# A change to a kernel

A Trainium2 kernel in raw Bass. Each change is traced through the code before it is run; then its result is given, and at the end why.

## The inputs

From the reference program:

~~~python
D_MODEL = 1024
BATCH = 1
SEQ = 256
DEPTH = 2
N_MIXERS = 2
RET_QK_DIM = 256
RET_HEADS = D_MODEL // RET_QK_DIM
RET_V_DIM = 2 * RET_QK_DIM
RET_QK = RET_HEADS * RET_QK_DIM
RET_V = RET_HEADS * RET_V_DIM
RET_CHUNK = 128
ROPE_BASE = 10000.0
DILATED_PAIRS = ((128, 1), (512, 4), (2048, 16))
ATT_GROUPS = 3
ATT_HEAD_DIM = 64
ATT_HEADS = D_MODEL // ATT_HEAD_DIM
ATT_GROUP_W = ATT_HEADS * ATT_HEAD_DIM
BAND_BLOCK = 128
NUM_BUCKETS = 32
MAX_DISTANCE = 2048
D_FF = ((8 * D_MODEL + 3 * 256 - 1) // (3 * 256)) * 256
DEEPNORM_ALPHA = (2 * DEPTH) ** 0.25
DEEPNORM_BETA = (8 * DEPTH) ** -0.25
LN_EPS = 1e-5
GN_EPS = 1e-5
D_MIX = D_MODEL
ATT_HEADS_2 = 8
ATT_HD = 64
D_ATT = ATT_HEADS_2 * ATT_HD
D_CONV = 256
CONV_GROUPS = 4
CONV_K = 31
D_RNN = 256
RNN_BLOCKS = 4
RNN_BD = D_RNN // RNN_BLOCKS
RNN_CONV_K = 4
RG_C = 8.0
Q_BLOCK = 128
EPS = 1e-6
Q0, Q1 = 0, D_ATT
K0, K1 = Q1, Q1 + D_ATT
V0, V1 = K1, K1 + D_ATT
F0, F1 = V1, V1 + ATT_HEADS_2
R0, R1 = C1, C1 + D_RNN
def setup_inputs(seed=0):
    out = dict(first_inputs(seed))
    for name, value in second_inputs(seed + 1).items():
        if name != "x":
            out[name + "_2"] = value
    return out
def setup_inputs(seed=0):
    import zlib
    import numpy as np
    out = dict(_drawn_inputs(seed))
    spreads = {}
    factors = {'rel_bias': 2.99,
     'norm1_g_2': 4.299,
     'conv_dw_b_2': 11.632,
     'conv_ln_g_2': 42.876,
     'conv_ln_b_2': 44.051,
     'rg_conv_b_2': 2.8,
     'rg_b_r_2': 24.07,
     'rg_b_i_2': 8.0,
     'norm2_g_2': 29.693,
     'final_g_2': 35.296}
    for name, (base, spread) in spreads.items():
        noise = np.random.default_rng([zlib.crc32(name.encode()), seed]).standard_normal(out[name].shape)
        drawn = base * np.exp(spread * noise) if base else spread * noise
        out[name] = __import__('jax').numpy.asarray(drawn.astype(out[name].dtype))
    for name, factor in factors.items():
        out[name] = (out[name] * factor).astype(out[name].dtype)
    return out
~~~

## The kernel

This version passes the check below. Parts that the changes do not touch are left out, as marked.

~~~python
from contextlib import ExitStack
import numpy as np
import concourse.bass as bass
from concourse import mybir
F32 = mybir.dt.float32
F32R = mybir.dt.float32r
U32 = mybir.dt.uint32
ACT = mybir.ActivationFunctionType
ALU = mybir.AluOpType
AX = mybir.AxisListType.X
P = 128
T = 256
D = 1024
DB = D // P
# ... lines 15 to 36 left out
RET_V, RET_QK, RET_G, RET_O = 16, 16, 32, 48
FFN_TILES = 6 * FU
ATT_TILES = 80
B2_TILES = 21 + 8 + 16 + 128 + 128
U_PICK, U_FREE = 56, 62
U_STEPS, U_LATE = 64, 66
START = {"ret": 0, "ffn0": 64, "att": 64 + FFN_TILES, "ffn1": 64 + FFN_TILES + ATT_TILES}
START["b0"] = START["ffn1"] + FFN_TILES
START["b1"] = START["b0"] + B2_TILES
TILES = START["b1"] + B2_TILES
EV = {"ret": 0, "ffn0": 32, "att": 32 + 4 * FU, "ffn1": 32 + 4 * FU + 48}
EV["b0"] = EV["ffn1"] + 4 * FU
# ... lines 49 to 52 left out
PAIR = {"ret": 0, "ffn0": 8, "ffn1": 8 + FU, "b0": 8 + 2 * FU, "b1": 8 + 2 * FU + 64}
# ... lines 54 to 62 left out
def build(nc, stream, x_in, consts, ret_c, att_c, vecs, rg_w, keys, scratch, out):
    with ExitStack() as ctx:
        def sb(name, cols, dt=F32):
            return ctx.enter_context(nc.sbuf_tensor(name, [P, *cols], dt))
        def sem(name):
            return ctx.enter_context(nc.semaphore(name))
        arena = sb("arena", [32768])
        xr = sb("xr", [NC_T, D])
# ... lines 71 to 102 left out
        zc, squares = ar(0, NC_T, D), ar(2048, D)
        ln_rows = ar(3072, 2, D)
# ... lines 105 to 110 left out
        norm_rows = nc.dram_tensor("norm_rows", (104, P), F32, kind="Internal").ap()
# ... lines 112 to 117 left out
        aq, ak, av = ar(8192, 24, T), ar(14336, 24, T), ar(20480, NC_T, G3 * D)
# ... lines 119 to 140 left out
        bd = ar(21632, 2, 2, P)
# ... lines 142 to 144 left out
        pq, pk = ar(8192, 16, T), ar(12288, 2, H2, P)
# ... lines 146 to 153 left out
        at_cand = pick_part(1152 + 4 * CANDS, 3, 2, 16)
        hot_out = [t[:, 0:2, :].rearrange("p h (a b) -> p h a b", a=16) for t in (mh, ml)]
        hot = [t.bitcast(F32) for t in hot_out]
        ee, ge = pick_part(0, 2, NC_T * H2, 16), pick_part(512, NC_T * H2, 16)
        tv, tf, ti = pick_part(768, 2, 2, 16), pick_part(832, 2, 2, 16), pick_part(896, 2, 2, 16).bitcast(U32)
        sv, ci = pick_part(960, 2, 16), pick_part(992, 2, 16).bitcast(U32)
        cr, crf = pick_part(1024, 2, 2, 16).bitcast(U32), pick_part(1088, 2, 2, 16)
        ci_cr = pick_part(992, 3, 2, 16).bitcast(U32)
        gd = pick_part(2176, 2, NC_T * H2)
        e1T, e2T, gT = (pickT[:, m, :] for m in range(3))
        oh = [t.rearrange("p a (b n) -> p (a b) n", b=2) for t in (mh, ml)]
        gated = [pick_part(512 * n, 4, P) for n in range(3)]
        raw_hid = [pick_part(1536 + T * n, T) for n in range(2)]
        hid = ar(0, NK, T)
        o_rows = ar(8192, NC_T, D)
        raw_ready = [sem(f"raw_ready{i}") for i in range(4)]
        w_hi, w_lo, mm_done, evac = sem("w_hi"), sem("w_lo"), sem("mm_done"), sem("evac")
        m_hi, m_lo = sem("m_hi"), sem("m_lo")
        const_in, vec_in, x_in_s, retc_in, attc_in = sem("const_in"), sem("vectors_in"), sem("x_in"), sem("retc_in"), sem("attc_in")
        x_turned, x_hi, x_lo = sem("x_turned"), sem("x_hi"), sem("x_lo")
        v_rows = [sem(f"value_rows{c}") for c in range(NC_T)]
        dve_step, act_step = sem("dve_step"), sem("act_step")
        n_acc0, n_row, n_mu, n_zc, n_std, n_by, n_turned, n_hi, n_lo, n_up = (
            sem(f"norm_{s}") for s in "first_chunk residual mean centred std diagonal turned "
            "hi lo updated".split())
        rows_in_vec, rows_copied, rows_stored, ln_in = (
            sem(f"norm_rows_{s}") for s in "turned copied stored loaded".split())
        rope_mm, rope_done = sem("rope_mm"), sem("rope_done")
        r_s, r_sd, r_y, r_yg, r_sq, r_var, r_std, r_out = (
            sem(f"ret_{s}") for s in "scores decayed y gated squares var std out".split())
        f_mid = sem("ffn_mid")
        silu_done, q_scaled = sem("silu_of_sums_done"), sem("att_queries_scaled")
        b_vec, b_vecc, b_store = sem("bias_vec"), sem("bias_vec_copied"), sem("bias_stored")
        b_in = [sem(f"bias_in{n}") for n in range(4)]
        a_shared, a_s1 = sem("att_scores_bank_shared"), sem("att_scores1")
        a_s, a_b, a_m1, a_m, a_e, a_p, a_t, a_tc, a_o, a_oc, a_hi, a_lo = (
            sem(f"att_{s}") for s in "scores biased max1 max exp probs turned turned_copied out out_copied hi lo".split())
        z_done, cum_done = sem("forget_z"), sem("forget_cum")
        z_abs, z_ln = sem("forget_abs"), sem("forget_ln")
        cv_y, cv_mean, cv_cen, cv_sq, cv_var, cv_std, cv_n, cv_o = (
            sem(f"conv_{s}") for s in "y mean centred squares var std normed out".split())
        bd_in, xc_done, rg_mm, rg_sig, rg_la, rg_exp, rg_m2, rg_mult, rg_o = (
            sem(s) for s in "bd_in rnn_x rnn_mm rnn_sigmoid rnn_log_a rnn_exp rnn_m2 rnn_mult rnn_out".split())
        sp_abs, sp_exp = sem("rate_abs"), sem("rate_exp")
        mask_in, rows_in = sem("mask_rounded"), sem("head_rows_in")
        cv_hi, cv_lo, rg_hi, rg_lo = sem("conv_hi"), sem("conv_lo"), sem("rnn_hi"), sem("rnn_lo")
        k_in, p_s, p_sc, pick_step, p_exp, p_e, p_t, p_tc = (
            sem(s) for s in "keys_in peer_scores peer_scores_copied peer_pick_step peer_exp "
            "peer_picked peer_turned peer_turned_copied".split())
        g_hot, g_gated = sem("peer_onehots"), sem("peer_gated_rows")
        g_mm, g_mul = sem("peer_gates"), sem("peer_weighted")
        g_put, g_late = sem("peer_gates_put"), sem("peer_late_weighted")
        o_ready, o_stored = sem("out_ready"), sem("out_stored")
        block = ctx.enter_context(nc.Block())
        NORMS = [("ln", "acc", V_LNG, V_LNB), ("ln", "acc", V_LNG + 8, V_LNB + 8),
                 ("ln", "acc", V_LNG + 16, V_LNB + 16), ("ln", "acc", V_LNG + 24, V_LNB + 24),
                 ("rms", None, V_N1, None), ("rms", "acc", V_N2, None),
                 ("rms", "acc", V_N1 + 8, None), ("rms", "acc", V_N2 + 8, None),
                 ("rms", "acc", V_FIN, None)]
        split_before = [8 * sum(j not in (3, 8) for j in range(k)) for k in range(10)]
        ln_before = [sum(m == "ln" for m, *_ in NORMS[:k]) for k in range(10)]
        acc_before = [sum(src == "acc" for _, src, _, _ in NORMS[:k]) for k in range(10)]
        row_before = [2 * sum(src is not None for _, src, _, _ in NORMS[:k]) for k in range(10)]
        def acc_tiles(k):
            return [START["ffn0"], START["att"], START["ffn1"], START["b0"], 0,
                    START["b0"] + 29, START["b1"], START["b1"] + 29, TILES][k]
        @block.sync
        def _(sp):
            def load(slot, g):
                sp.dma_start(raw[:, slot, :], stream[bass.ds(g, 1), :, :].rearrange("a p n -> p (a n)")) \
                    .then_inc(raw_ready[slot], 16)
            def rows_behind(b):
                n = b - START["att"]
                if 14 <= n < 30 and (n - 14) % 4 < 3:
                    h, g = divmod((n - 14) // 4 * 3 + (n - 14) % 4, 3)
                elif 37 <= n < 73:
                    h, g = 4 + (n - 37) // 3, (n - 37) % 3
                else:
                    return
                if h == 0 and g == 0:
                    sp.wait_ge(b_store, 16)
                    sp.wait_ge(n_up, 4)
                if h >= 4:
                    sp.wait_ge(a_b, h - 3)
                sp.dma_start(bs[:, h % 4, g, :], bass.AP(
                    scratch.tensor, (g * AH + h) * 384, [[1, P], [1, T]])).then_inc(b_in[h % 4], 16)
            def one_by_one(first, sources):
                for b, g in enumerate(sources, first):
                    sp.wait_ge(mm_done, b - 3)
                    load(b % 4, g)
                    rows_behind(b)
            def in_order(first, end):
                a, z = (first + 3) // 4, end // 4
                one_by_one(first, range(first, 4 * a))
                with sp.Fori(a, z) as i:
                    for s in range(4):
                        sp.wait_ge(mm_done, i * 4 + (s - 3))
                        load(s, i * 4 + s)
                one_by_one(4 * z, range(4 * z, end))
            def in_parts(first, parts):
                for b, (g, part) in enumerate(parts, first):
                    if b >= 4:
                        sp.wait_ge(mm_done, b - 3)
                    elif b == 2:
                        sp.wait_ge(x_in_s, 16)
                    sp.dma_start(raw[:, b % 4, :].rearrange("p (m n) -> p m n", m=4),
                                 stream[bass.ds(g, 4), :, 2 * P * part:2 * P * (part + 1)].rearrange("m p n -> p m n")) \
                        .then_inc(raw_ready[b % 4], 16)
                    rows_behind(b)
            def value_parts(g, count):
                return [(g + j // 4 * 4, j % 4) for j in range(count)]
            def out_parts(g, order):
                return [(g + 4 * h, part) for part in order for h in range(2)]
            in_parts(0, value_parts(RET_V, 16))
            one_by_one(RET_QK, range(16))
            in_order(RET_G, START["att"])
            def att_pair(p):
                return [START["att"] + 24 * (i % 2) + 8 * (i // 2) + p for i in range(6)]
            one_by_one(START["att"], att_pair(0))
            in_parts(START["att"] + 6, value_parts(START["att"] + 48, 24))
            for p in range(1, DB):
                one_by_one(START["att"] + 24 + 6 * p, att_pair(p))
            in_parts(START["att"] + 72, [(START["att"] + 72 + 4 * h, part) for part, h in ATT_OUT])
            in_order(START["ffn1"], START["b0"])
            for name, end in (("b0", START["b1"]), ("b1", TILES)):
                g = START[name]
                one_by_one(g, [g + j for j in B_FIRST])
                in_parts(g + 7, value_parts(g + B_VALUES, 4))
                one_by_one(g + 11, [g + j for j in B_REST])
                in_parts(g + 21, out_parts(g + 21, B_PARTS))
                in_order(g + 29, end)
        @block.gpsimd
        def _(pool):
            pool.dma_start(xr[:, :, :], x_in.rearrange("(c p) d -> p c d", p=P)).then_inc(x_in_s, 16)
# ... lines 288 to 304 stand in the diff
            pool.wait_ge(n_up, 4)
# ... lines 306 to 317 stand in the diff
                pool.wait_ge(o_ready, c + 1)
                pool.dma_start(out[c * P:(c + 1) * P, :], o_rows[:, c, :]).then_inc(o_stored, 16)
            pool.wait_ge(o_stored, 32)
        @block.scalar
        def _(act):
            A = nc.scalar.activation
            steps = [0]
            def link(ins):
                steps[0] = steps[0] + 1
                ins.then_inc(act_step, 1)
                act.wait_ge(act_step, steps[0])
            def hi(b, i=None, body=0):
                if i is None and b >= TILES:
                    return
                n = 0 if i is None else i
                act.wait_ge(raw_ready[b % 4], 16 * (b // 4 + 1) + n * (4 * body))
                if b >= 4:
                    act.wait_ge(mm_done, (b - 3) + n * body)
                A(wh[b % 4][:, :, :], raw[:, b % 4, :].rearrange("p (a b) -> p a b", a=DB), ACT.Copy) \
                    .then_inc(w_hi, 1)
            def evacuate(g, e, dst, func=ACT.Copy, i=None, body=0, ebody=0, scale=1.0, bias=None,
                         src=None, rows=P, back=False):
                n = 0 if i is None else i
                act.wait_ge(mm_done, g + 1 + n * body)
                src = ps_t[0:rows, e % 2, 0:T] if src is None else src
                if back:
                    src = src.rearrange("p (c t) -> p c t", c=NC_T)[:, :, ::-1]
                    dst = dst.rearrange("p (c t) -> p c t", c=NC_T)
                kw = {} if bias is None else {"bias": bias}
                A(dst, src, func, scale=scale, **kw).then_inc(evac, 1)
            def run(g0, e0, count, dst, **kw):
                func = kw.get("func", ACT.Copy)
                with act.Fori(0, count // 4) as i:
                    if func != ACT.Copy:
                        A(unused, ones[:, 0:1], func)
                    for j in range(4):
                        hi(g0 + j + 2, i, 4)
                        evacuate(g0 + j, e0 + j, dst(i * 4 + j), i=i, body=4, **kw)
            def silu_of_sum(e, n, dst, i=None, body=0):
                act.wait_ge(evac, e + 1 + (0 if i is None else i * body))
                A(dst, sums[:, n % 2, :], ACT.Silu).then_inc(silu_done, 1)
            def values(g0, n0, count, dst):
                for m in range(count):
                    hi(g0 + m + 2)
                    if m % 4 == 3:
                        n = m // 4
                        act.wait_ge(mm_done, g0 + m + 1)
                        A(dst[:, 0, 512 * n:512 * (n + 1)], ps_a[:, 2 * ((n0 + n) % 2), :], ACT.Copy) \
                            .then_inc(v_rows[0], 1)
            def one(ap, n):
                return ap[:, bass.ds(n, 1), :].rearrange("p a b -> p (a b)")
            def pair_hi(src, u, i=None, step=0, tile=0, body=0):
                n = 0 if i is None else i
                if tile:
                    act.wait_ge(mm_done, tile + n * body)
                s = 2 * (u % 2)
                A(mh[:, s:s + 2, :], src, ACT.Copy).then_inc(m_hi, 1)
            def norm(k, nxt=None):
# ... lines 376 to 378 left out
                for c in range(NC_T):
                    if kind == "ln":
                        act.wait_ge(n_mu, 2 * ln_before[k] + c + 1)
                    elif source is None:
                        act.wait_ge(n_up, 2 * ln_before[k - 1] + c + 1)
# ... lines 384 to 387 left out
                    A(nst[:, c, 3:4], nst[:, c, 2:3], ACT.Sqrt, bias=vec[:, eps:eps + 1], scale=1.0 / D) \
                        .then_inc(n_std, 1)
                    if nxt is not None:
# ... lines 391 to 409 left out
            for m in range(16):
                hi(m + 2)
                if m % 4 == 3:
                    h = m // 4
                    v = vt[:, 0, RV * h:RV * (h + 1)]
                    act.wait_ge(mm_done, m + 1)
# ... lines 416 to 431 left out
            for n in range(16):
                hi(RET_G + n + 2)
# ... lines 434 to 450 left out
            norm(0, START["ffn0"])
            def ffn(k):
                name = f"ffn{k}"
                g0, e0, u0 = START[name], EV[name], PAIR[name]
# ... lines 455 to 459 left out
                def pair(u, tile, i=None):
                    n = 0 if i is None else i
# ... lines 462 to 474 left out
            norm(1, START["att"])
            g0, e0 = START["att"], EV["att"]
# ... lines 477 to 551 left out
            norm(2, START["ffn1"])
            ffn(1)
            norm(3)
            norm(4, START["b0"])
            for k in range(2):
                g0, e0 = START[f"b{k}"], EV[f"b{k}"]
# ... lines 558 to 584 left out
                for p in range(27):
# ... lines 586 to 608 left out
                    elif p == 10:
                        act.wait_ge(mm_done, g0 + 11)
# ... lines 611 to 646 left out
                def keys_scored(j):
                    for c in range(NC_T):
                        act.wait_ge(p_s, 8 * k + 2 * j + c + 1)
                        A(sc[:, 8 * c + 2 * j:8 * c + 2 * j + 2, :, :],
                          ps_a[:, (2 * j + c) % 4, :].rearrange("p (a b c) -> p a b c", a=2, b=2), ACT.Copy) \
                            .then_inc(p_sc, 1)
# ... lines 653 to 665 left out
                act.wait_ge(pick_step, 8 * PICK_STEPS * (k + 1))
                A(ge, ge, ACT.Exp).then_inc(p_exp, 1)
# ... lines 668 to 670 left out
                act.wait_ge(p_t, k + 1)
                for c in range(NC_T):
                    A(pickT[:, 0:3, c * P:(c + 1) * P], ps_x[:, c, 0:384].rearrange("p (a b) -> p a b", a=3),
                      ACT.Copy).then_inc(p_tc, 1)
# ... lines 675 to 686 left out
                def late_hidden(n):
                    g, m, known = gu + U_FREE + n, U_FREE + n, min(4 * n, T)
                    act.wait_ge(mm_done, g + 1)
# ... lines 690 to 697 left out
                def put_gates(n):
                    first = U_FREE + n + 1
                    act.wait_ge(g_mm, U_STEPS * k + n + 1)
                    A(hid[:, first:NK, 4 * n:4 * n + 4],
                      ps_a[:, n % 4, :].rearrange("p (t m) -> p m t", t=4)[:, first:NK, :], ACT.Copy).then_inc(g_put, 1)
                act.wait_ge(p_tc, 2 * (k + 1))
# ... lines 704 to 717 left out
                with act.Fori(0, 31) as i:
                    for j in range(4):
                        hi(gv + j + 2, i, 4)
                        if j % 2:
                            u = j // 2 + 2
                            pair_hi(hid[:, bass.ds(i * 4 + 2 * u, 2), :], u0 + u, i, 2, gv + j + 1, 4)
                for j in range(124, 126):
                    hi(gv + j + 2)
                norm(6 + 2 * k, START["b1"] if k == 0 else None)
        @block.vector
        def _(dve):
            V = nc.vector
            steps = [0]
            def link(ins, wait=True):
                steps[0] = steps[0] + 1
                ins.then_inc(dve_step, 1)
                if wait:
                    dve.wait_ge(dve_step, steps[0])
            def lo(b, i=None, body=0):
                if i is None and b >= TILES:
                    return
                n = 0 if i is None else i
                dve.wait_ge(w_hi, b + 1 + n * body)
                V.tensor_tensor(wl[b % 4][:, :, :], raw[:, b % 4, :].rearrange("p (a b) -> p a b", a=DB),
                                wh[b % 4][:, :, :].bitcast(F32), ALU.subtract).then_inc(w_lo, 1)
            def sum_halves(g, e, dst, i=None, body=0):
                dve.wait_ge(mm_done, g + 1 + (0 if i is None else i * body))
                V.tensor_reduce(dst, ps_t[:, e % 2, :].rearrange("p (a t) -> p t a", a=2), AX, ALU.add).then_inc(evac, 1)
            def pair_lo(src, u, i=None, step=0):
                n = 0 if i is None else i
                dve.wait_ge(m_hi, u + 1 + n * step)
                s = 2 * (u % 2)
                V.tensor_tensor(ml[:, s:s + 2, :], src, mh[:, s:s + 2, :].bitcast(F32), ALU.subtract) \
                    .then_inc(m_lo, 1)
            def residual(k, c):
                ln = NORMS[k][0] == "ln"
                total = {"accum_out": nst[:, c, 0:1]} if ln else {}
                return V.scalar_tensor_tensor(out=xr_halves[:, c, :, :], in0=xr_halves[:, c, :, :],
                                              scalar=ALPHA if ln else 1.0, in1=acc_rows[:, c, :, :],
                                              op0=ALU.mult, op1=ALU.add, **total)
            def norm(k, nxt=None, first_sum=None):
                kind, source, gain, bias = NORMS[k]
                ln, split = kind == "ln", k not in (3, 8)
                def chunk_row(c):
                    if source == "acc":
                        if c == 0:
                            dve.wait_ge(n_acc0, acc_before[k] + 1)
                        else:
                            dve.wait_ge(mm_done, acc_tiles(k))
                        residual(k, c).then_inc(n_row, 1)
                    if ln:
                        dve.wait_ge(n_row, row_before[k] + c + 1)
# ... lines 770 to 776 stand in the diff
                def scaled(c):
                    dve.wait_ge(n_std, 2 * k + c + 1)
                    link(V.reciprocal(nst[:, c, 4:5], nst[:, c, 3:4]))
                    if split:
                        V.tensor_scalar(by_rstd[:, c, :], ident, nst[:, c, 4:5], None, ALU.mult).then_inc(n_by, 1)
                def updated(c):
                    V.scalar_tensor_tensor(out=xr[:, c, :], in0=zc[:, c, :], scalar=nst[:, c, 4:5],
                                           in1=ln_rows[:, 1, :], op0=ALU.mult, op1=ALU.add).then_inc(n_up, 1)
                chunk_row(0)
                if ln:
                    centred(0)
                chunk_row(1)
                scaled(0)
# ... lines 790 to 796 stand in the diff
                    centred(1)
                elif split:
                    lo(nxt)
                scaled(1)
                if k == 3:
                    updated(1)
                elif k == 8:
                    V.scalar_tensor_tensor(out=o_rows[:, 1, :], in0=xr[:, 1, :], scalar=nst[:, 1, 4:5],
                                           in1=ln_rows[:, 0, :], op0=ALU.mult, op1=ALU.mult).then_inc(o_ready, 1)
                if not split:
                    return
                lo(nxt if ln else nxt + 1)
                for b in range(DB):
                    dve.wait_ge(n_hi, split_before[k] + b + 1)
                    if ln:
                        V.scalar_tensor_tensor(out=xl[:, b, :], in0=zT[b], scalar=vec[:, bias + b:bias + b + 1],
                                               in1=xh[:, b, :].bitcast(F32), op0=ALU.add, op1=ALU.subtract) \
                            .then_inc(n_lo, 1)
                    else:
                        V.scalar_tensor_tensor(out=xl[:, b, :], in0=zT[b], scalar=vec[:, gain + b:gain + b + 1],
                                               in1=xh[:, b, :].bitcast(F32), op0=ALU.mult, op1=ALU.subtract) \
                            .then_inc(n_lo, 1)
                if ln:
                    lo(nxt + 1)
                    for c in range(NC_T):
                        lo(nxt + 2 + c)
                        updated(c)
                        if c == 0:
                            first_sum()
            lo(0)
            lo(1)
            dve.wait_ge(const_in, 16)
            dve.wait_ge(vec_in, 16)
            V.tensor_tensor(head_rows[:, :], ident[:, 0:H2], ident[:, 32:32 + H2], ALU.add).then_inc(rows_in, 1)
            lam = vec[:, V_LAM:V_LAM + 4]
            link(V.tensor_scalar(spw[:, 0, :], lam, -1.0, None, ALU.mult))
            V.tensor_tensor(spw[:, 1, :], spw[:, 0, :], lam, ALU.max).then_inc(sp_abs, 1)
            for g in range(4):
# ... lines 835 to 850 left out
            def values(g0, n0, count, dst):
                for m in range(count):
                    lo(g0 + m + 2)
                    if m % 4 == 3:
                        n = m // 4
                        dve.wait_ge(mm_done, g0 + m + 1)
                        V.tensor_copy(dst[:, 1, 512 * n:512 * (n + 1)], ps_a[:, 2 * ((n0 + n) % 2) + 1, :]) \
                            .then_inc(v_rows[1], 1)
            for m in range(16):
                lo(m + 2)
                if m % 4 == 3:
                    h = m // 4
                    v, bank = vt[:, 1, RV * h:RV * (h + 1)], ps_a[:, 2 * (h % 2) + 1, :]
                    dve.wait_ge(mm_done, m + 1)
# ... lines 865 to 902 left out
            for n in range(16):
                lo(RET_G + n + 2)
                if n >= 2:
                    dve.wait_ge(silu_done, n - 1)
                sum_halves(RET_G + n, 16 + n, sums[:, n % 2, :])
# ... lines 908 to 945 left out
            def a_sums(k, g, e, u, j, i=None):
                n = 0 if i is None else i
# ... lines 948 to 952 left out
            norm(0, START["ffn0"], lambda: a_sums(0, START["ffn0"], EV["ffn0"], 0, 0))
            def ffn(k):
                name = f"ffn{k}"
                g0, e0, u0 = START[name], EV[name], PAIR[name]
                silus = 16 + 2 * FU * k
                def mid(u, e, i=None):
                    n = 0 if i is None else i
# ... lines 960 to 981 left out
            g0, e0 = START["att"], EV["att"]
# ... lines 983 to 991 left out
            norm(1, START["att"], lambda: qk_sum(0, 0))
# ... lines 993 to 1065 left out
            norm(2, START["ffn1"], lambda: a_sums(1, START["ffn1"], EV["ffn1"], 0, 0))
            ffn(1)
            norm(3)
            norm(4, START["b0"])
            for k in range(2):
                g0, e0 = START[f"b{k}"], EV[f"b{k}"]
# ... lines 1072 to 1094 left out
                def taps(first, end, blocks=(0, 1)):
                    for t in range(first, end):
# ... lines 1097 to 1119 left out
                def mixed_lo(hi_done, lo_done, first):
                    dve.wait_ge(hi_done, k + 1)
                    b = slice(first, first + 2)
# ... lines 1123 to 1161 left out
                dve.wait_ge(mm_done, g0 + 11)
# ... lines 1163 to 1220 left out
                def count(ins):
                    pick[0] = pick[0] + 1
                    ins.then_inc(pick_step, 1)
                def so_far(i):
                    dve.wait_ge(pick_step, PICK_STEPS * (8 * k + i) + pick[0])
# ... lines 1226 to 1231 left out
                for i in range(8):
# ... lines 1233 to 1248 left out
                    first, second = slice(0, 8), slice(8, 16)
                    cur = sc[:, n:n + 2, :, :]
                    dve.wait_ge(p_sc, 8 * k + i + 1)
                    for a, s in sides:
                        count(V.max(tv[:, a, s, first], cur[:, a, s, :]))
                    so_far(i)
                    for a, s in sides[:3]:
                        key_at(a, s, first, cur)
                    tile()
                    key_at(1, 1, first, cur)
                    for a, s in sides:
                        count(V.match_replace(best[:, a, s, :], tv[:, a, s, first], cur[:, a, s, :], LOWEST))
# ... lines 1261 to 1275 left out
                    for a in range(2):
                        count(V.max(sv[:, a, first], cand[:, a, :]))
                    so_far(i)
                    count(V.tensor_copy(tf, ti))
                    for a in range(2):
                        count(V.max_index(ci[:, a, first], sv[:, a, first], cand[:, a, :]))
                    tile()
                    for a in range(2):
                        count(V.match_replace(cand2[:, a, :], sv[:, a, first], cand[:, a, :], LOWEST))
# ... lines 1285 to 1325 left out
                dve.wait_ge(p_exp, k + 1)
                link(V.tensor_reduce(gd[:, 0, :], ge, AX, ALU.add))
                link(V.reciprocal(gd[:, 1, :], gd[:, 0, :]))
                V.tensor_tensor(ge, ge, gd[:, 1, :].unsqueeze(2).to_broadcast([P, NC_T * H2, 16]), ALU.mult) \
                    .then_inc(p_e, 1)
                for j in range(U_PICK + 4, U_FREE + 2):
                    lo(gu + j)
                dve.wait_ge(p_tc, 2 * (k + 1))
# ... lines 1334 to 1367 left out
                with dve.Fori(0, 31) as i:
                    for j in range(4):
                        lo(gv + j + 2, i, 4)
                        if j % 2:
                            u = j // 2 + 2
                            pair_lo(hid[:, bass.ds(i * 4 + 2 * u, 2), :], u0 + u, i, 2)
                for j in range(124, 126):
                    lo(gv + j + 2)
                norm(6 + 2 * k, START["b1"] if k == 0 else None)
        @block.tensor
        def _(pe):
            M = nc.tensor.matmul
            def passes(out_ap, parts_l, parts_r, first=True, last=True, skip=False):
                (lh, ll), (rh, rl) = parts_l, parts_r
                M(out_ap, lh, rh, start=first, stop=False, skip_group_check=skip)
                M(out_ap, lh, rl, start=False, stop=False, skip_group_check=skip)
                return M(out_ap, ll, rh, start=False, stop=last, skip_group_check=skip)
            def wait_tile(b, i, body):
                pe.wait_ge(w_lo, b + 1 + (0 if i is None else i * body))
            def wait_free(e, i, ebody):
                if e >= 2:
                    pe.wait_ge(evac, e - 1 + (0 if i is None else i * ebody))
            def tile_a(b, e, i=None, body=0, ebody=0, norm=None):
                wait_tile(b, i, body)
                wait_free(e, i, ebody)
                for c in range(DB):
                    if norm is not None:
# ... lines 1395 to 1397 left out
                ins.then_inc(mm_done, 1)
            def tile_sums(b, e, i=None, body=0, ebody=0, norm=None):
# ... lines 1400 to 1402 left out
                for c in range(DB):
                    if norm is not None:
# ... lines 1405 to 1408 left out
                ins.then_inc(mm_done, 1)
            def tile_b(b, u, j, first=False, last=False, i=None, body=0, ustep=0):
                wait_tile(b, i, body)
                pe.wait_ge(m_lo, u + 1 + (0 if i is None else i * ustep))
                s = 2 * (u % 2) + j
                for c in range(NC_T):
                    t = slice(c * P, (c + 1) * P)
                    for h in range(2):
                        ins = passes(ps_a[:, 2 * c + h, :], (mh[:, s, t], ml[:, s, t]),
                                     (wh[b % 4][:, 4 * h:4 * h + 4, :].rearrange("p a b -> p (a b)"),
                                      wl[b % 4][:, 4 * h:4 * h + 4, :].rearrange("p a b -> p (a b)")),
                                     first, last, skip=True)
                ins.then_inc(mm_done, 1)
            def last_pair(b, u):
# ... lines 1423 to 1435 left out
                ins.then_inc(mm_done, 2)
            def out_part(b, first, h, part, mixed, wait_part):
                wait_tile(b, None, 0)
                wait_part(part)
                for kb in range(2):
                    high, low = mixed(2 * part + kb)
                    for c in range(NC_T):
                        t = slice(c * P, (c + 1) * P)
                        ins = passes(ps_a[:, 2 * c + h, :], (high[:, t], low[:, t]),
                                     (wh[b % 4][:, kb:DB:2, :], wl[b % 4][:, kb:DB:2, :]),
                                     first and kb == 0, False, skip=True)
                ins.then_inc(mm_done, 1)
            def last_parts(b, part, mixed, wait_part):
# ... lines 1449 to 1459 left out
                ins.then_inc(mm_done, 2)
# ... lines 1461 to 1464 left out
            def values(g0, n0, count):
                for m in range(count):
# ... lines 1467 to 1479 left out
                    ins.then_inc(mm_done, 1)
# ... lines 1481 to 1483 left out
            def norm(k):
                kind = NORMS[k][0]
                src = zc if kind == "ln" else xr
                for c in range(NC_T):
                    pe.wait_ge(n_by, split_before[k] // 4 + c + 1)
                    if kind == "ln":
                        pe.wait_ge(n_zc, 2 * ln_before[k] + c + 1)
# ... lines 1491 to 1551 left out
            for n in range(16):
                tile_sums(RET_G + n, 16 + n)
# ... lines 1554 to 1563 left out
            tile_b(RET_O, 0, 0, first=True)
# ... lines 1565 to 1574 left out
            def ffn(k):
                name = f"ffn{k}"
                g0, e0, u0 = START[name], EV[name], PAIR[name]
                for j in range(4):
                    tile_sums(g0 + j, e0 + j, norm=2 * k if j == 0 else None)
                for v in range(2):
# ... lines 1581 to 1583 left out
                    for j in range(2):
                        tile_b(b + 4 + j, u0 + v, j, first=(v == 0 and j == 0))
# ... lines 1586 to 1595 left out
            g0, e0 = START["att"], EV["att"]
# ... lines 1597 to 1653 left out
            def att_values(p):
                pe.wait_ge(a_tc, 6 * p + 6)
                for g in range(G3):
                    for s in range(2):
                        c0 = g * D + (2 * p + s) * HD
                        M(ps[64 * s:64 * s + HD, 7, T:2 * T], av[:, 0, c0:c0 + HD],
                          turned_at[s][:, g * T:(g + 1) * T], start=(g == 0), stop=False, skip_group_check=True)
                for g in range(G3):
                    for s in range(2):
                        c0, o = g * D + (2 * p + s) * HD, 768 + g * P
# ... lines 1664 to 1671 left out
            def att_out(j):
                part, h = ATT_OUT[j]
                out_part(g0 + 72 + j, part == 0, h, part, att_mixed, att_part)
            for p in range(1, DB):
                for i in range(6):
                    tile_sums(g0 + 24 + 6 * p + i, e0 + 6 * p + i)
                    if i == 0:
                        if p > 1:
                            att_turn(2 * p - 3)
                        att_scores1(p - 1)
                    elif i == 1 and p > 1:
                        att_values(p - 2)
                    elif i == 2:
                        att_scores0(p - 1)
                    elif i == 5:
                        att_turn(2 * p - 2)
            att_out(0)
            att_turn(13)
            pe.wait_ge(evac, e0 + 48)
            att_scores1(7)
            att_out(1)
            att_values(6)
            att_scores0(7)
            att_out(2)
            pe.wait_ge(a_m, AH)
            pe.wait_ge(a_tc, 3 * AH - 6)
            att_out(3)
            att_turn(14)
            att_out(4)
            att_turn(15)
            att_out(5)
            att_values(7)
            last_parts(g0 + 78, 3, att_mixed, att_part)
            norm(2)
            ffn(1)
            norm(4)
            for k in range(2):
                g0, e0 = START[f"b{k}"], EV[f"b{k}"]
# ... lines 1710 to 1716 stand in the diff
                    ins.then_inc(rg_mm, 1)
                def att2_scores(j):
                    if j:
                        pe.wait_ge(a_e, n0 + 2 * j)
                    else:
                        pe.wait_ge(rg_sig, 4 * (k + 1))
                        pe.wait_ge(cum_done, k + 1)
                        pe.wait_ge(mask_in, 2 * (k + 1))
                        pe.wait_ge(rows_in, 1)
                    pe.wait_ge(evac, e0 + 9 + 2 * j)
                    for c in (1, 0):
                        w = T if c else P
                        o = 0 if c else T
                        for s in range(2):
                            r = 64 * s
                            M(ps[:, s, o:o + w], q2[r:r + HD, j, c * P:(c + 1) * P], k2[r:r + HD, j, 0:w],
                              start=True, stop=False)
                        for s in range(2):
                            decayed = head_rows[:, 2 * j + s:2 * j + s + 1].to_broadcast([P, P])
                            M(ps[:, s, o:o + w], decayed, decay_r[:, 0:w], start=False, stop=False)
                            ins = M(ps[:, s, o + w - P:o + w], ident_r, tri_r, start=False, stop=True)
                            if c == 0:
                                ins.then_inc(a_s, 1)
                def att2_turn(h):
                    s = h % 2
                    pe.wait_ge(a_p, n0 + h + 1)
                    if h:
                        pe.wait_ge(a_tc, 3 * AH + H2 * k + h)
                    nc.tensor.transpose(ps_x[:, 0, 0:P], p2[:, s, T:T + P], ident)
                    nc.tensor.transpose(ps_x[:, 0, P:T], p2[:, s, 0:P], ident)
                    nc.tensor.transpose(ps_x[:, 0, T:T + P], p2[:, s, P:T], ident).then_inc(a_t, 1)
                def att2_out(j):
                    pe.wait_ge(a_tc, 3 * AH + H2 * k + 2 * j + 2)
                    if j == 0:
                        all_values(11 + k)
                    if j:
                        pe.wait_ge(a_oc, n0 + 2 * j)
                    for s in range(2):
# ... lines 1755 to 1761 left out
                def value_part(b, part):
# ... lines 1763 to 1769 left out
                    ins.then_inc(mm_done, 1)
# ... lines 1771 to 1774 left out
                    ins.then_inc(done, 1)
                def b_mixed(d):
                    return (mh[:, 1 + d, :], ml[:, 1 + d, :]) if d < 3 else (xh[:, d, :], xl[:, d, :])
                def b_part(part):
                    if part < 2:
                        pe.wait_ge(a_lo, DB + 4 * k + 2 * part + 2)
                    else:
                        pe.wait_ge(cv_lo if part == 2 else rg_lo, k + 1)
                for p in range(27):
                    if p < 7:
                        tile_a(g0 + p, e0 + p, norm=4 + 2 * k if p == 0 else None)
                    elif p < 11:
                        value_part(g0 + p, p - 7)
                    elif p < 21:
                        tile_a(g0 + p, e0 + p - 4)
                    else:
                        if p == 21:
                            pe.wait_ge(a_e, n0 + H2)
                        out_part(g0 + p, p < 23, (p - 21) % 2, B_PARTS[(p - 21) // 2], b_mixed, b_part)
                    j = (p - 13) // 2
                    if p == 5:
                        rnn_gates()
                    elif 13 <= p < 23 and p % 2:
                        if j:
                            att2_turn(2 * j - 1)
                        if j < 4:
                            att2_scores(j)
                    elif 14 <= p < 23:
                        if j:
                            att2_out(j - 1)
                        if j < 4:
                            att2_turn(2 * j)
                    elif p == 23:
                        pe.wait_ge(evac, e0 + 17)
                        conv_sum(cy, cv_y, 0, cv_mean)
                    elif p == 24:
                        conv_sum(csq, cv_sq, 1, cv_var)
                last_parts(g0 + 27, B_PARTS[3], b_mixed, b_part)
# ... lines 1813 to 1819 stand in the diff
                        for h in (2 * j, 2 * j + 1):
                            for s in range(2):
                                o = (h % 2) * 256 + s * P
                                ins = M(ps_a[:, (2 * j + c) % 4, o:o + P], pq[:, 2 * h + s, c * P:(c + 1) * P],
                                        pk[:, s, h, :], start=True, stop=True)
                        ins.then_inc(p_s, 1)
                for q in range(16):
                    tile_a(g0 + 29 + q, e0 + 17 + q, norm=5 + 2 * k if q == 0 else None)
                    if q in (4, 8, 12):
                        key_scores(q // 4 - 1)
                for q in range(4):
                    tile_a(g0 + 45 + q, e0 + 33 + q)
                    if q == 0:
                        key_scores(3)
                run(tile_a, g0 + 49, e0 + 37, U_PICK - 4)
                for j in range(U_PICK, U_PICK + 4):
                    tile_a(g0 + 45 + j, e0 + 33 + j)
                pe.wait_ge(p_e, k + 1)
                for c in range(NC_T):
                    for m, src in enumerate((ee[:, 0, :, :], ee[:, 1, :, :], ge)):
                        ins = nc.tensor.transpose(ps_x[:, c, m * P:(m + 1) * P],
                                                  src[:, 8 * c:8 * c + 8, :].rearrange("p h j -> p (h j)"), ident)
                ins.then_inc(p_t, 1)
                for j in range(U_PICK + 4, U_FREE):
                    tile_a(g0 + 45 + j, e0 + 33 + j)
                def gates(n):
                    pe.wait_ge(g_gated, U_STEPS * k + n + 1)
                    if n >= 4:
                        pe.wait_ge(g_mul, U_STEPS * k + n - 3)
                        pe.wait_ge(g_put, U_STEPS * k + n - 3)
                    elif n == 0:
                        pe.wait_ge(p_sc, 8 * (k + 1))
                    for j in range(4):
                        ins = M(ps_a[:, n % 4, j * P:(j + 1) * P], gated[n % 3][:, j, :],
                                oh[n % 2][:, 4 + j, :].bitcast(F32), start=True, stop=True)
                    ins.then_inc(g_mm, 1)
                for n in range(U_LATE):
                    tile_a(g0 + 45 + U_FREE + n, e0 + 33 + U_FREE + n)
# ... lines 1858 to 1861 left out
                for j in range(4):
                    tile_b(gv + j, u0 + j // 2, j % 2, first=(j == 0))
# ... lines 1864 to 1910 left out
def kernel(**inputs):
# ... lines 1912 to 1937 left out
    for k in range(2):
        w = a["w_in_2"][k]
        forget = np.zeros((D, P), np.float32)
# ... lines 1941 to 1963 left out
    rg_w = np.zeros((2, P, 2, 2, P), np.float32)
    for m, name in enumerate(("rg_w_r_2", "rg_w_i_2")):
        for h in range(4):
            r = slice(64 * (h % 2), 64 * (h % 2) + 64)
            rg_w[:, r, m, h // 2, r] = a[name][:, h]
    keys = np.stack([a["peer_k1_2"], a["peer_k2_2"]], 1).transpose(0, 4, 1, 2, 3)
# ... lines 1970 to 1973 left out
    arrays = {"stream": stream, "x": a["x"].reshape(T, D), "consts": constants(), "ret_c": retention_constants(),
              "att_c": att_c, "vecs": vecs, "rg_w": rg_w, "keys": keys}
# ... lines 1976 to 1979 left out
    out = nc.dram_tensor("out_dram", (T, D), F32, kind="ExternalOutput").ap()
    build(nc, args["stream"], args["x"], args["consts"], args["ret_c"], args["att_c"], args["vecs"],
          args["rg_w"], args["keys"], scratch, out)
    r = run_bass_kernel_spmd(nc, [{k + "_dram": v for k, v in arrays.items()}], core_ids=[0])
    return r.results[0]["out_dram"].reshape(1, T, D)
~~~

## The check

Each version is built for the chip and then run in the instruction-level simulator with its race detector on. The run must end, and the outputs must be finite and agree with the reference within bounds. A version can fail by a data race, a semaphore race, a deadlock, NaN or inf, wrong values, a read of memory that it has not written, or a refusal by the build. The simulator fills memory that was never written with NaN and refuses most reads of bytes that still belong to an earlier tile. The race detector takes semaphore waits and drains, with what follows from them, as order. Queue order serves between TensorE's matmuls and transposes, except in the row-tile case below; on another engine it does not order a compute instruction's write after an earlier compute instruction's read, whatever the distance. It also counts as data races, when nothing orders them, two engines on one PSUM bank and 32-partition quadrant, reads included; two matmuls from different row tiles of one tiling mode into one bank and quadrant; and two Pool instructions in which different Q7 cores both read or both write the same 16 partitions, the cores being counted from each operand's start partition. A wait on an engine's compute instruction covers its earlier compute instructions. Most reads of SBUF or PSUM bytes last written under another tensor's name are refused, padding included.

## Change 1, to the kernel above

~~~diff
--- before.py
+++ after.py
@@ -288,17 +288,21 @@
             pool.dma_start(vec[:, :], vecs).then_inc(vec_in, 16)
             pool.wait_ge(x_turned, 4)
             pool.dma_start(rc, ret_c).then_inc(retc_in, 16)
-            def gains(k):
-                pool.dma_start(ln_rows, bass.AP(norm_rows.tensor, 8 * k * P, [[0, P], [32 * P, 2], [1, D]])) \
-                    .then_inc(ln_in, 16)
+            def gains(k, first=None):
+                for n in range(8):
+                    if first is not None:
+                        pool.wait_ge(mm_done, first + 3 * n)
+                    pool.dma_start(ln_rows[:, n // 4, n % 4 * T:(n % 4 + 1) * T],
+                                   bass.AP(norm_rows.tensor, 32 * P * (n // 4) + 8 * k * P + n % 4 * T, [[0, P], [1, T]])) \
+                        .then_inc(ln_in, 16)
             pool.wait_ge(rows_copied, 1)
             pool.dma_start(norm_rows, vec_rows[0:104, :]).then_inc(rows_stored, 16)
             pool.wait_ge(rows_stored, 16)
-            gains(0)
-            pool.wait_ge(n_up, 2)
-            gains(1)
+            gains(0, RET_G)
             pool.wait_ge(n_lo, split_before[1])
             pool.dma_start(ac[0:33, :], att_c).then_inc(attc_in, 16)
+            pool.wait_ge(n_up, 2)
+            gains(1, START["ffn0"] + 8)
             pool.wait_ge(b_vecc, G3)
             pool.dma_start(scratch.rearrange("g h x -> h g x"), bv[0:AH, :, :]).then_inc(b_store, 16)
             pool.wait_ge(b_store, 16)
@@ -306,12 +310,18 @@
             pool.wait_ge(a_b, AH)
             gains(2)
             pool.wait_ge(n_up, 6)
-            gains(3)
+            gains(3, START["ffn1"] + 8)
             for k in range(2):
+                g0 = START[f"b{k}"]
                 pool.wait_ge(n_lo, split_before[5 + 2 * k])
-                pool.dma_start(bd, rg_w[k]).then_inc(bd_in, 16)
+                for m in range(2):
+                    pool.wait_ge(mm_done, g0 + 1 + m)
+                    pool.dma_start(bd[:, m, :, :], rg_w[k, :, m, :, :]).then_inc(bd_in, 16)
                 pool.wait_ge(n_lo, split_before[6 + 2 * k])
-                pool.dma_start(pk, keys[k]).then_inc(k_in, 16)
+                for j in range(4):
+                    pool.wait_ge(mm_done, g0 + 30 + 3 * j)
+                    for m in range(2):
+                        pool.dma_start(pk[:, m, 2 * j:2 * j + 2, :], keys[k, :, m, 2 * j:2 * j + 2, :]).then_inc(k_in, 16)
             pool.wait_ge(m_lo, PAIR["b1"] + 10)
             pool.dma_start(ln_rows[:, 0, :], bass.AP(norm_rows.tensor, V_FIN * P, [[0, P], [1, D]])).then_inc(ln_in, 16)
             for c in range(NC_T):
@@ -770,7 +780,7 @@
                         V.tensor_scalar(nst[:, c, 1:2], nst[:, c, 0:1], -1.0 / D, None, ALU.mult).then_inc(n_mu, 1)
                 def centred(c):
                     if c == 0:
-                        dve.wait_ge(ln_in, 16 * (ln_before[k] + 1))
+                        dve.wait_ge(ln_in, 8 * 16 * (ln_before[k] + 1))
                     dve.wait_ge(n_mu, 2 * ln_before[k] + c + 1)
                     V.scalar_tensor_tensor(out=zc[:, c, :], in0=xr[:, c, :], scalar=nst[:, c, 1:2],
                                            in1=ln_rows[:, 0, :], op0=ALU.add, op1=ALU.mult).then_inc(n_zc, 1)
@@ -790,7 +800,7 @@
                 if k == 3:
                     updated(0)
                 elif k == 8:
-                    dve.wait_ge(ln_in, 16 * 5)
+                    dve.wait_ge(ln_in, 8 * 16 * 4 + 16)
                     V.scalar_tensor_tensor(out=o_rows[:, 0, :], in0=xr[:, 0, :], scalar=nst[:, 0, 4:5],
                                            in1=ln_rows[:, 0, :], op0=ALU.mult, op1=ALU.mult).then_inc(o_ready, 1)
                 if ln:
@@ -1710,7 +1720,7 @@
                 n0 = AH + H2 * k
                 def rnn_gates():
                     pe.wait_ge(xc_done, k + 1)
-                    pe.wait_ge(bd_in, 16 * (k + 1))
+                    pe.wait_ge(bd_in, 2 * 16 * (k + 1))
                     for m in range(2):
                         for b in range(2):
                             ins = M(ps_a[:, m, b * T:(b + 1) * T], bd[:, m, b, :], xc[:, b, :], start=True, stop=True)
@@ -1813,7 +1823,7 @@
                 norm(5 + 2 * k)
                 def key_scores(j):
                     pe.wait_ge(evac, e0 + 17 + 4 * j + 4)
-                    pe.wait_ge(k_in, 16 * (k + 1))
+                    pe.wait_ge(k_in, 16 * (8 * k + 2 * j + 2))
                     for c in range(NC_T):
                         if j >= 2:
                             pe.wait_ge(p_sc, 8 * k + 2 * j + c - 3)
~~~

### Trace

1. The hunks in order.
- Pool, `gains`: one DMA becomes eight, each of 256 columns of `ln_rows`, each with `ln_in` +16, optionally gated on `mm_done`. The `att_c` load moves ahead of `gains(1)`.
- Pool, later: `gains(3)` is gated. `bd` is loaded in two DMAs and `pk` in eight, in four gated pairs, on `bd_in` and `k_in`.
- Vector, `centred`: the wait is now `8 * 16 * (ln_before[k] + 1)`. In norm 8 it is `8 * 16 * 4 + 16`.
- Tensor, `rnn_gates`: the wait is `2 * 16 * (k + 1)`. In `key_scores` it is `16 * (8 * k + 2 * j + 2)`.

2. Coverage of `ln_rows`. For n=0 the destination is row 0, columns 0:256, from offset 8kP. For n=3 it is columns 768:1024 from 8kP+768. For n=4 it is row 1, columns 0:256, from 32P+8kP. For n=7 it is row 1, columns 768:1024, from 32P+8kP+768. The old pattern had row step 32P and column count D, so the same bytes arrive. Each operand is a [128, 256] SBUF slice with a broadcast DRAM source, and a DMA source may repeat.

3. Do the `ln_in` counts hold? Norm 0 waits for 128 = 8 DMAs × 16, exactly everything issued so far. The next group starts behind `n_up` 2, and `updated` comes after `centred(0)`, so no later increment can be outstanding at that wait. Norm 1 waits for 256 before `n_up` 4, and `gains(2)` stands behind `n_up` 4. Norm 2 waits for 384 with `gains(3)` behind `n_up` 6, and norm 3 waits for 512. The final gain row adds 16, giving 528, which is the wait of norm 8. Every one of these waits needs the full total of issued DMAs, so each has a single meaning.

4. Could the new `mm_done` gates stall Pool for ever? `gains(0, RET_G)` ends at 32+21 = 53, while norm 0 stands after the stream up to 64. `gains(1)` ends at 64+8+21 = 93. D_FF is 2816, which `FFN_TILES = 6 * FU` fits with FU = 11, or 66 tiles; norm 1 then begins after mm_done 130. `gains(3)` has the same room in `ffn1`. The tiles of those spans do not consume the gains being loaded. For `bd` the gates are g0+1 and g0+2; `rnn_gates` runs at p=5, when mm_done is heading to g0+6. For `pk` the gates are g0+30, 33, 36, 39; `key_scores(0)` runs after tile g0+33, whose increment makes g0+34. Each consumer comes after its gate, so no cycle is formed.

5. Does the moved `att_c` load break an order? Its own wait `n_lo, split_before[1]` stays in front. It formerly also stood behind `n_up` 2. The old `n_up` 2 wait comes from norm 0's `updated`, which reads `zc` and `ln_rows`. The definition of `ac` is among the omitted lines, so an overlap of `ac` with `zc` cannot be read. In the Vector stream, all eight `n_lo` of norm 0 are issued before the updates, so this load is allowed earlier than before. Nothing printed shows an overlap, and no finding follows. The other loads only get later within spans in which the old code could already write at any moment.

6. `bd`. `bd[:, m, :, :]` takes `rg_w[k, :, m, :, :]`, and both are [128, 2, 128]. The wait is 32 for k=0 and 64 for k=1. The k=1 loads stand behind `n_lo, split_before[7]`, which comes after layer 0's gates. Total-count waits again; this closes.

7. `pk` data. Pair j loads `pk[:, 0, 2j:2j+2, :]` and `pk[:, 1, 2j:2j+2, :]`. `key_scores(j)` reads `pk[:, s, h, :]` with h = 2j, 2j+1 and s = 0, 1, precisely the bytes of pair j. So correctness rests on the wait proving that pair j has landed.

8. `k_in` traced for k=0. Pool at mm_done ≥ g0+30 issues D0 and D1. At mm_done ≥ g0+33 it issues D2 and D3, with no wait on `k_in` between. The Tensor queue: q=3 (tile g0+32) brings mm_done to g0+33; q=4 (tile g0+33) brings it to g0+34; then `key_scores(0)` waits `k_in` ≥ 32. Question: can D2 or D3 be in flight before that wait is satisfied? Yes: their gate opened one tile before the wait was reached. The value 32 is D0+D1 if they finish first, or 16 from D0 plus partial increments of D1, D2 and D3.

9. Is there an order among these DMAs that closes it? They share the Pool queue. The Trainium skill's DMA page states that a DMA's 16 engines finish independently, that two DMAs in flight sharing one semaphore can let a wait pass before the earlier one has fully landed, and that the full count must be unambiguous. The gap of three tiles is time, not a wait. Nothing in Pool or elsewhere waits for `k_in` 32 before D2 is issued, as the only `k_in` wait is the one in `key_scores`.

10. The other trips. j=1: the wait 64 is reached after tile g0+37 (mm_done g0+38), while D4 and D5 are released at g0+36. j=2: the wait 96 comes after g0+41, while D6 and D7 are released at g0+39. Both are the same shape. j=3: the wait 128 equals all eight, so it is unambiguous. For k=1 the waits are 160, 192, 224 and 256, with the first three ambiguous likewise. The loads of k=1 stand behind norm 7, after 128 was awaited.

11. Does the `evac` wait in `key_scores` help? `evac` ≥ e0+21+4j orders Scalar's evacuations, not the DMAs. It does delay the Tensor wait further, leaving D2 and D3 still more likely to be issued by then.

12. Weighing. Counts of `ln_in` and `bd_in` close on totals, no deadlock appears, shapes and addresses match. The intermediate waits on `k_in` can be met by increments of a later pair, with no order between. That is expected to be reported as a semaphore race first at `key_scores(0)` of layer 0. Stale `pk` bytes are the consequence behind it, though in simulated timing the data would probably have landed. The forecast is a semaphore race.

Verdict before the run: it fails with a semaphore race (chance of passing: 10 in 100).

### Result

The version failed with a semaphore race.

~~~text
SemaphoreRace: PE (I-15103) waits for semaphore $199 keys_in >= 32, which can be met by Pool (I-760) (incremented it to 16), Pool (I-761) (incremented it to 32) and also by Pool (I-763) (incremented it to 48), Pool (I-764) (incremented it to 64): on hardware the wait may pass after either.
~~~

## Trying a fix

Step 8 found it: `keys_in >= 32` is the wait of `key_scores(0)`; I-760 and I-761 are pair 0, I-763 and I-764 pair 1. Pool must await each pair before issuing the next, which also mends the like waits of step 10.

~~~diff
--- before.py
+++ after.py
@@ -320,4 +320,6 @@
                 pool.wait_ge(n_lo, split_before[6 + 2 * k])
                 for j in range(4):
+                    if j:
+                        pool.wait_ge(k_in, 16 * (8 * k + 2 * j))
                     pool.wait_ge(mm_done, g0 + 30 + 3 * j)
                     for m in range(2):
~~~

Pool now waits for 32, 64 and 96 in layer 0 and 160, 192 and 224 in layer 1, so a later pair's increments follow those each Tensor wait counted. Each Pool wait covers only DMAs already issued, so no deadlock arises. Layer 1's first pair stays ordered behind layer 0's wait for 128. The remaining risk is a hidden fault, perhaps the earlier `att_c` load, whose destination's place is left out. Chance of passing: 87 in 100.

The patched version passed the check.

The patch cures the fault: each later pair is now issued only after Pool has seen the earlier pairs land. The run confirms this for the simulator and its race detector; the patched version was not run on a chip. It gives up having two pairs of `pk` loads in flight together; a semaphore for each pair would keep that. Everything else in the change stays.

## Why change 1 failed

The deciding rule: an increment that a wait did not count is harmless if it is ordered after the wait or after the increments that the wait counted. Pair 1's increments were ordered after neither. The Trainium skill's DMA page gives the ground: engines finish independently, and two DMAs in flight on one semaphore can satisfy a wait before the earlier has landed.

Before the change each layer had one `pk` DMA, and the wait asked for the total of the `pk` loads issued so far.

By that page the result on a chip could be wrong too: matmuls could read `pk` bytes not yet landed. Not run on a chip.

The trace in hindsight. The forecast was right, by the real cause. Steps 8 and 9 decided it.

Step 9 puts one thing loosely: where it has "the full count must be unambiguous", the page says that only the full 16 means landed, and asks for one semaphore per in-flight slot. The inference stands.

Step 10's later pairs recount correctly: releases at g0+36 and g0+39 against waits at g0+38 and g0+42. The message names only the first.

Step 4 has norm 1 begin after mm_done 130, but `chunk_row` asks for that count only for chunk 1. Chunk 0, and with it the `ln_in` wait in `centred(0)`, stands behind `n_acc0`, whose increment is among the left-out lines. The patched version keeps the gates of `gains(1)`, and its run ended without a deadlock.

Step 5 could not settle the left-out definition of `ac`. The patched version keeps that reordered load, as well as the `ln_in` and `bd_in` totals, so its pass settles those doubts for this checker.

To carry over. When several DMAs share one semaphore and a wait asks for only part of their total, check whether a later DMA can be issued before that wait has passed and before the DMAs that it counts have been seen to land; if so, that intermediate count does not prove that the counted DMAs landed.
